# A change to a kernel

A Trainium2 kernel in Tile. Each change is traced through the code before it is run; then its result is given, and at the end why.

## The inputs

From the reference program:

~~~python
D_MODEL = 1024
BATCH = 1
SEQ = 1024
DEPTH = 1
PLE_DIM = 256
CONV_WIDTH = 512
CONV_GROUPS = 8
CONV_K = 3
N_HEADS = 8
N_KV_HEADS = 2
HEAD_DIM = 64
GROUP_SIZE = N_HEADS // N_KV_HEADS
ATTN_WIDTH = N_HEADS * HEAD_DIM
KV_WIDTH = N_KV_HEADS * HEAD_DIM
MIX_WIDTH = CONV_WIDTH + ATTN_WIDTH
N_BRANCH = 3
IN_COLS = 3 * CONV_WIDTH + ATTN_WIDTH + 2 * N_BRANCH * KV_WIDTH + N_BRANCH * N_HEADS
CMP_LEN = 32
CMP_STRIDE = 16
SEL_BLOCK = 64
N_SEL = 8
WINDOW = 512
Q_BLOCK = 128
D_FF = 2816
FFN_K = 3
ROPE_THETA = 10000.0
EPS = 1e-6
NEG = -1e30
SEL_FORCE = 1e4
kernel_name = 'hybrid_shortconv_nsa_convffn_ple'
_first_inputs = setup_inputs
_narrow_inputs = setup_inputs
~~~

The reference program's inputs, by name, type and shape:

~~~text
x: float32 [1, 1024, 1024]
p: float32 [1, 1, 1024, 256]
g_mix: float32 [1, 1024]
w_in: float32 [1, 1024, 2840]
w_conv_mix: float32 [1, 3, 512]
cmp_pe_k: float32 [1, 32, 64]
cmp_w1_k: float32 [1, 2048, 64]
cmp_w2_k: float32 [1, 64, 64]
cmp_pe_v: float32 [1, 32, 64]
cmp_w1_v: float32 [1, 2048, 64]
cmp_w2_v: float32 [1, 64, 64]
g_gn_conv: float32 [1, 512]
g_gn_attn: float32 [1, 512]
w_out: float32 [1, 1024, 1024]
g_ffn: float32 [1, 1024]
w_up: float32 [1, 1024, 5632]
w_ffn_conv: float32 [1, 3, 5632]
w_down: float32 [1, 2816, 1024]
g_ple: float32 [1, 1024]
w_ple_gate: float32 [1, 1024, 1024]
w_ple_proj: float32 [1, 256, 1024]
g_final: float32 [1024]
~~~

## The kernel

This version passes the check below. Parts that the changes do not touch are left out, as marked.

~~~python
import math
from contextlib import ExitStack
import numpy as np
import concourse.bass as bass
import concourse.tile as tile
from concourse import mybir
from concourse._compat import with_exitstack
F32 = mybir.dt.float32
F32R = mybir.dt.float32r
I32 = mybir.dt.int32
AF = mybir.ActivationFunctionType
ALU = mybir.AluOpType
AX = mybir.AxisListType
P = 128
S = 1024
D = 1024
KC = D // P
CW = 512
NH = 8
HD = 64
NG = 2
DFF = 2816
NF = DFF // P
NI = S // P
NEG = -1e30
EPS = 1e-6
SCALE = HD ** -0.5
GS = 2
V_MIX, V_FFN, V_PLE, V_FIN, V_GNC, V_GNA, V_CONV, V_FCONV = 0, 8, 16, 24, 32, 36, 40, 52
NV = 52 + 3 * 2 * NF
@with_exitstack
def hybrid_layer(ctx: ExitStack, tc: tile.TileContext, xT, pT, w_in, w_vg, w_out, w_up, w_down,
# ... lines 33 to 35 left out
    const = ctx.enter_context(tc.tile_pool(name="const", bufs=1))
    small = ctx.enter_context(tc.tile_pool(name="small", bufs=2))
    pages = ctx.enter_context(tc.tile_pool(name="pages", bufs=1))
    psum = ctx.enter_context(tc.tile_pool(name="psum", bufs=1, space=bass.MemoryType.PSUM))
    dram = ctx.enter_context(tc.tile_pool(name="dram", bufs=1, space=bass.MemoryType.DRAM))
    mix, wstack = ExitStack(), ExitStack()
    mixp = mix.enter_context(tc.tile_pool(name="mix", bufs=1, side="right"))
    wpools = [wstack.enter_context(tc.tile_pool(name="weights", bufs=1))]
    def page(shape, name, dt=F32):
        return pages.tile(shape, dt, tag="pg", name=name, bufs=NPAGE)
    def wpage(shape, name, dt=F32):
        return wpools[-1].tile(shape, dt, tag="wt", name=name, bufs=NWT)
    def bank(name):
        return psum.tile([P, 512], F32, tag="pb", name=name, bufs=NPB)
    def sbank(name):
        return psum.tile([P, 512], F32, tag="sb", name=name, bufs=8 - NPB)
    def pair(name):
        return [sbank(f"{name}_0"), bank(f"{name}_1")]
    def f32(ap):
        return ap.bitcast(F32)
    def hs(hf):
        return slice(hf * 512, hf * 512 + 512)
    vec = const.tile([P, NV], F32, name="vec")
    load(vec, vecs)
    ident = const.tile([P, P], F32, name="ident")
    same = const.tile([P, P], F32, name="same")
    ones = const.tile([P, 2], F32, name="ones")
    nc.vector.memset(ones, 1.0)
    zero = const.tile([P, 1], F32, name="zero")
    nc.vector.memset(zero, 0.0)
    eps = const.tile([P, 1], F32, name="eps")
    nc.vector.memset(eps, EPS)
    warm = const.tile([P, 1], F32, name="warm")
    nc.scalar.activation(warm, zero, AF.Copy)
    def col(k):
        return vec[:, k:k + 1]
    lo_of = ["dve"]
    def split(x, hi, lo, hi_eng="act", lo_eng=None):
        if hi_eng == "act":
            nc.scalar.activation(hi, x, AF.Copy)
        else:
            nc.vector.tensor_copy(hi, x)
        (nc.gpsimd if (lo_eng or lo_of[0]) == "pool" else nc.vector).tensor_sub(lo, x, f32(hi))
    def split_gain(x, g, hi, lo):
        nc.scalar.activation(hi, x, AF.Copy, scale=g)
        nc.vector.scalar_tensor_tensor(lo, x, g, f32(hi), op0=ALU.mult, op1=ALU.subtract)
    opool = []
    order, src_of, raw_of, parts_of, got, sent = [], {}, {}, {}, [0], [0]
    hold = {"out00", "up0"}
    with_raw = {}
    def plan(key, src, n):
        order.append(key)
        src_of[key] = (src, n)
    def fetch(upto):
        while got[0] < min(upto, len(order)) and order[got[0]] not in hold:
            key = order[got[0]]
            got[0] += 1
            src, n = src_of[key]
            if key.startswith("out"):
                raw = opool[0].tile([P, n], F32, tag="or", name=f"{key}_r", bufs=2)
            else:
                raw = wpools[-1].tile([P, n], F32, tag="wr", name=f"{key}_r", bufs=NWR)
            load(raw, src)
            raw_of[key] = raw
    def send(upto):
        fetch(upto)
        while sent[0] < min(upto, got[0]):
# ... lines 103 to 106 left out
            if key.startswith("out"):
                hi, lo = (opool[0].tile([P, n], F32R, tag="ot", name=f"{key}_{u}", bufs=4) for u in "hl")
            else:
                hi = wpage([P, n], f"{key}_h", F32R)
                lo = wpage([P, n], f"{key}_l", F32R)
            split(raw, hi, lo, lo_eng="pool" if key[:2] in POOLK else None)
            parts_of[key] = (hi, lo)
            if key in with_raw:
                with_raw[key](raw)
    def weights(key, width=P, ahead=None):
        send(order.index(key) + 1 + (AHEAD if ahead is None else ahead))
        hi, lo = parts_of.pop(key)
        n = src_of[key][1] // width
        return [[t[:, k * width:(k + 1) * width] for k in range(n)] for t in (hi, lo)]
    def mm3(ps, wh, wl, mh, ml, start, stop):
        nc.tensor.matmul(ps, wh, mh, start=start, stop=False)
        nc.tensor.matmul(ps, wh, ml, start=False, stop=False)
        nc.tensor.matmul(ps, wl, mh, start=False, stop=stop)
    def proj(w, mov, ps_of, halves=(0, 1)):
        wh, wl = w
        mh, ml = mov
        n = len(wh)
        for hf in halves:
            for k in range(n):
                mm3(ps_of(hf), wh[k], wl[k], mh[k][:, hs(hf)], ml[k][:, hs(hf)], k == 0, k == n - 1)
    def both(ps):
        return lambda hf: ps[hf]
    def each(fn, out_, ps, *more):
        for hf in range(2):
            fn(out_[:, hs(hf)], ps[hf], *[m[:, hs(hf)] for m in more])
    def sumsq(acc, x, first, name, eng=None):
        if first:
            nc.scalar.activation(acc, x, AF.Square)
        else:
            sq = page([P, x.shape[-1]], name + "sq")
            nc.scalar.activation(sq, x, AF.Square)
            (eng or nc.vector).tensor_add(acc, acc, sq)
    def rsqrt(ms, n, name, eng=None):
        v = eng or nc.vector
        f = ms.shape[-1]
        if name not in NEWTON:
            rs = small.tile([P, 32], F32, tag="rr", name=name + "rr", bufs=1)[:, 0:f]
            nc.scalar.activation(rs, ms, AF.Sqrt, bias=eps, scale=1.0 / n)
            nc.vector.reciprocal(rs, rs)
            return rs
        bits = small.tile([P, 32], I32, tag="nb", name=name + "nb", bufs=1)[:, 0:f]
        x, y = (small.tile([P, 32], F32, tag="n" + u, name=name + "n" + u, bufs=1)[:, 0:f] for u in "xy")
        t = bits.bitcast(F32)
        v.tensor_scalar(x, ms, 1.0 / n, EPS, op0=ALU.mult, op1=ALU.add)
        v.tensor_scalar(bits, x.bitcast(I32), 1, None, op0=ALU.logical_shift_right)
        v.tensor_scalar(y.bitcast(I32), bits, -1.0, float(0x5F3759DF), op0=ALU.mult, op1=ALU.add)
        for _ in range(3):
            v.tensor_mul(t, y, y)
            v.scalar_tensor_tensor(t, t, -0.5, x, op0=ALU.mult, op1=ALU.mult)
            v.scalar_tensor_tensor(y, t, 1.5, y, op0=ALU.add, op1=ALU.mult)
        return y
    def rstd_steps(res, accs, n, name, room=page, also=None):
# ... lines 164 to 166 left out
        for q, acc in enumerate(accs):
            tr = page([P, t], f"{name}tr{q}")
            nc.vector.transpose(tr, acc)
            red = page([P, f], name + "red1") if q else small.tile([P, 32], F32, tag="red", name=name + "red", bufs=1)
            nc.vector.tensor_reduce(red[:, 0:f], tr.rearrange("p (f b) -> p f b", b=32), axis=AX.X, op=ALU.add)
            reds.append(red)
        yield
        ps = bank(name + "s")
# ... lines 175 to 177 left out
        rb = room([P, t], name + "rb")
        nc.vector.transpose(rb, rs.unsqueeze(2).to_broadcast([P, f, 32]))
        res.append(rb)
        if also:
            also(rs)
        yield
    def rstd_rows(accs, n, name, also=None):
        res = []
        for _ in rstd_steps(res, accs, n, name, page, also):
            pass
        return res[0]
    def plan_in(t):
        plan(f"in{t}", w_in[t], KC * P)
# ... lines 191 to 196 left out
    for a in range(0, KC, 3):
        n = min(3, KC - a) * 280
        plan(f"vg{a}", w_vg[:, a * 280:a * 280 + n], n)
    for j in range(4):
        for t in (16 + j, 8 + j, 12 + j):
            plan_in(t)
    for part in range(2):
        for c in range(KC):
            plan(f"out{part}{c}", w_out[c][:, part * 512:part * 512 + 512], 512)
    groups = [list(range(a, min(a + GS, NF))) for a in range(0, NF, GS)]
    for n in range(len(groups) + 1):
        if n < len(groups):
# ... lines 209 to 225 left out
    for t in range(2):
        raw = wpools[-1].tile([P, KC * P], F32, tag="wr", name=f"in{t}_r", bufs=NWR)
        first.append((raw, wpage([P, KC * P], f"in{t}_h", F32R), wpage([P, KC * P], f"in{t}_l", F32R)))
        parts_of[f"in{t}"] = first[t][1:]
    got[0] = sent[0] = 2
    cut = (slice(0, 2 * P), slice(2 * P, KC * P))
    def first_load(t, u):
        load(first[t][0][:, cut[u]], w_in[t][:, cut[u]])
    def first_split(t, u):
        split(*[v[:, cut[u]] for v in first[t]], hi_eng=HE[u])
    first_load(0, 0)
    load(xts[0][:, hs(0)], xT[0][:, hs(0)])
    load(xts[0][:, hs(1)], xT[0][:, hs(1)])
    if not ORD:
        first_load(1, 0)
    load(xts[1], xT[1])
# ... lines 242 to 249 left out
    for k in range(KC):
# ... lines 251 to 254 left out
        if k == 0:
# ... lines 256 to 258 left out
            first_split(1, 0)
        else:
            split_gain(xts[k], col(V_MIX + k), h_, l_)
        if k == 1:
            first_split(0, 1)
            first_split(1, 1)
    for k in range(KC):
        sumsq(xacc, xts[k], k == 0, f"x{k}", nc.gpsimd if k in XPOOL else nc.vector)
    xm = (xh, xl)
    cosr = page([P, S], "cosr")
# ... lines 269 to 274 left out
        for (wh, wl), ps in ((wa, pa), (wb, pb)):
            for hf in range(2):
                mm3(ps[hf], wh[k], wl[k], xh[k][:, hs(hf)], xl[k][:, hs(hf)], k == 0, k == KC - 1)
    rstd = const.tile([P, NI], F32, name="rstd")
    def columns(rs):
        for g in range(4):
            sl = slice(32 * g, 32 * g + 32)
            nc.scalar.activation(rstd[sl], rs[sl, g::4], AF.Copy)
    rb = rstd_rows([xacc], D, "x", columns)
    nc.vector.tensor_mul(cosr, cosr, rb)
    nc.gpsimd.tensor_mul(sinr, sinr, rb)
    def rope_pair(pa, pb, name):
        o1, o2, m1, m2 = (page([P, S], name + q) for q in ("o1", "o2", "m1", "m2"))
        each(nc.vector.tensor_mul, o1, pa, cosr)
        each(nc.vector.tensor_mul, o2, pa, sinr)
        each(nc.vector.tensor_mul, m1, pb, sinr)
        each(nc.vector.tensor_mul, m2, pb, cosr)
        nc.vector.tensor_sub(o1, o1, m1)
        nc.vector.tensor_add(o2, o2, m2)
        h1, l1, h2, l2 = (page([P, S], name + q, F32R) for q in ("h1", "l1", "h2", "l2"))
        split(o1, h1, l1, lo_eng="pool")
        split(o2, h2, l2, lo_eng="pool")
        return [h1, h2, l1, l2]
    ks = [page([P, S], f"ks{g}", F32R) for g in range(NG)]
    kw = [mixp.tile([P, NI, 192], F32R, name=f"kw{g}") for g in range(NG)]
    comps = rope_pair(pa, pb, "k")
    for q, o in enumerate(comps):
        for g in range(NG):
            load(f32(ks[g])[32 * q:32 * q + 32, :], f32(o)[32 * g:32 * g + 32, :])
            load(f32(kw[g])[32 * q:32 * q + 32, :, 0:P],
                 f32(o)[64 + 32 * g:96 + 32 * g, :].rearrange("p (i q) -> p i q", q=P))
    LP = S + 16
    cmp_stack = ExitStack()
    cmpp = cmp_stack.enter_context(tc.tile_pool(name="cmpp", bufs=1, side="right"))
    ckb = cmpp.tile([P, 2, 64], F32, name="ckb")
    load(ckb, rope_c)
    vc = mixp.tile([64, NG, HD], F32, name="vc")
    def cmp_proj(kind):
        n = "kv"[kind] + "cmp"
        pk = pair(n)
        proj(weights(f"in{2 + kind}"), xm, both(pk))
        kv = page([P, S], n + "kv")
        each(nc.vector.tensor_mul, kv, pk, rb)
        kh = page([P, S], n + "kh", F32R)
        kl = page([P, S], n + "kl", F32R)
        split(kv, kh, kl)
        return kh, kl
    def pe_part(kind):
        n = "kv"[kind] + "cmp"
        pe = cmpp.tile([P, 16], F32, name=n + "pe")
        load(pe, c_pe[kind])
        w1s[kind] = cmpp.tile([P, HD], F32, name=n + "w1s")
        def run(raw):
            w1p = page([P, 16, HD], n + "w1p")
            nc.vector.tensor_mul(w1p, raw.rearrange("p (q d) -> p q d", d=HD), pe.unsqueeze(2).to_broadcast([P, 16, HD]))
            nc.vector.tensor_reduce(w1s[kind], w1p.rearrange("p q d -> p d q"), axis=AX.X, op=ALU.add)
        with_raw[f"c1{kind}"] = run
    w1s = [None, None]
    pe_part(0)
    pe_part(1)
    def stack(kind, kh, kl):
        n = "kv"[kind] + "cmp"
        st = []
        for q, o in enumerate((kh, kl)):
            s = cmpp.tile([P, NG, LP], F32R, tag="kst", name=f"{n}st{q}", bufs=2)
            nc.vector.tensor_copy(s[:, :, S - 1:], zero.unsqueeze(2).to_broadcast([P, NG, LP - S + 1]))
            for g in range(NG):
                load(f32(s)[0:64, g, 0:S], f32(o)[64 * g:64 * g + 64, :])
                load(f32(s)[64:128, g, 0:S - 1], f32(o)[64 * g:64 * g + 64, 1:])
            st.append(s)
        return st
    def compress(kind, st):
        n = "kv"[kind] + "cmp"
        w1h, w1l = weights(f"c1{kind}", width=16 * HD)
        ph = bank(n + "h")
        for q in range(16):
# ... lines 351 to 355 left out
        bias = cmpp.tile([64, 1], F32, tag="b", name=n + "b")
        nc.vector.tensor_copy(bias, pbias[0:64, 0:1])
        hid = cmpp.tile([64, P], F32, tag="hid", name=n + "hid")
        nc.scalar.activation(hid, ph[0:64, 0:P], AF.Silu, bias=bias)
        hh = cmpp.tile([64, P], F32R, tag="hh", name=n + "hh")
        hl = cmpp.tile([64, P], F32R, tag="hl", name=n + "hl")
        split(hid, hh, hl, lo_eng="dve")
        w2 = cmpp.tile([64, 2 * P], F32, tag="w2", name=n + "w2")
        load(w2, c_w2[kind])
        w2h = cmpp.tile([64, 2 * P], F32R, tag="w2h", name=n + "w2h")
        w2l = cmpp.tile([64, 2 * P], F32R, tag="w2l", name=n + "w2l")
        split(w2, w2h, w2l, lo_eng="dve")
        po = bank(n + "o")
        if kind == 0:
# ... lines 370 to 372 left out
            ta = cmpp.tile([P, NG, 64], F32, name="kca")
            tb = ckb
            nc.vector.tensor_mul(ta, po[:, 0:P].rearrange("p (g c) -> p g c", g=NG),
                                 ckb[:, 0:1, :].to_broadcast([P, NG, 64]))
            nc.vector.tensor_mul(tb, po[:, P:2 * P].rearrange("p (g c) -> p g c", g=NG),
                                 ckb[:, 1:2, :].to_broadcast([P, NG, 64]))
            nc.vector.tensor_add(ta, ta, tb)
            kch = cmpp.tile([P, NG, 64], F32R, name="kch")
            kcl = cmpp.tile([P, NG, 64], F32R, name="kcl")
            split(ta, kch, kcl, lo_eng="dve")
            for g in range(NG):
                for o, r in ((kch, slice(0, 64)), (kcl, slice(64, 128))):
                    nc.scalar.activation(kw[g][r, :, P:192], f32(o)[r, g:g + 1, :].to_broadcast([64, NI, 64]),
                                         AF.Copy)
        else:
            for g in range(NG):
                mm3(po[0:64, g * 64:(g + 1) * 64], hh[:, g * 64:(g + 1) * 64], hl[:, g * 64:(g + 1) * 64],
                    w2h[:, 0:64], w2l[:, 0:64], True, True)
            nc.vector.tensor_copy(vc, po[0:64, 0:P].rearrange("p (g d) -> p g d", g=NG))
    qd = dram.tile([P, NG, 4, S], F32, name="qd")
    def queries(g, between=None):
        ps = []
        for q in range(2):
            t = pair(f"q{g}{q}")
            proj(weights(f"in{4 + 2 * g + q}"), xm, both(t))
            ps.append(t)
            if between and q == 0:
                between()
        parts = rope_pair(ps[0], ps[1], f"q{g}")
        send(sent[0] + 2)
        for q, o in enumerate(parts):
            load(qd[32 * q:32 * q + 32, g].rearrange("r a t -> a r t"), f32(o))
# ... lines 405 to 408 left out
    vst = stack(1, *vc_parts)
    queries(1, lambda: compress(1, vst))
    cmp_stack.close()
    halves = mix.enter_context(tc.tile_pool(name="halves", bufs=1, side="right"))
    def half(shape, name, dt=F32):
        return halves.tile(shape, dt, tag="hp", name=name, bufs=NHALF)
    vsw = [page([P, 4, 256], f"vsw{k}") for k in range(2)]
    gates = mixp.tile([P, NI, NH, 3], F32, name="gates")
# ... lines 417 to 421 left out
    for i in range(NI):
        sl = slice(i * P, (i + 1) * P)
        pv = bank(f"pv{i}")
        for k in range(KC):
            mm3(pv[:, 0:280], xh[k][:, sl], xl[k][:, sl], wvh[k], wvl[k], k == 0, k == KC - 1)
        nc.scalar.activation(vsw[i // 4][:, i % 4, :], pv[:, 0:256], AF.Copy, scale=rstd[:, i:i + 1])
        nc.scalar.activation(gates[:, i], pv[:, 256:280].rearrange("p (h b) -> p h b", b=3), AF.Sigmoid,
                             scale=rstd[:, i:i + 1])
    class Block:
        pass
    def q_load(i):
# ... lines 433 to 441 left out
        b.stat = mixp.tile([P, 11, NH], F32, bufs=2, tag="stat", name=f"stat{i}")
# ... lines 443 to 445 left out
    wm = mixp.tile([P, 640], F32, name="wm")
    load(wm, wmask)
    cm = mixp.tile([P, NI, 64], F32, name="cm")
    load(cm, cmask)
    c01 = mixp.tile([P, 64], F32, name="c01")
    load(c01, cones)
    tk = mixp.tile([P, 2, 4, 16], F32, name="tk")
    load(tk, topk)
    def bc(ap, n):
        return ap.unsqueeze(2).to_broadcast([P, ap.shape[1], n])
    def evac(out_, in_):
        nc.scalar.activation(out_, in_, AF.Copy)
    def score(b, ps, h, segs):
        for c0, n, k in segs:
            nc.tensor.matmul(ps[:, c0:c0 + n], b.qa[:, h, :], k, start=True, stop=False)
            nc.tensor.matmul(ps[:, c0:c0 + n], b.qb[:, h, :], k, start=False, stop=True)
    def factor(b, den, rec, branch, name):
        nc.vector.reciprocal(rec, den)
        cx = half([P, 4, NG, 64], f"{name}f{b.i}")
        for g in range(NG):
            nc.gpsimd.tensor_mul(cx[:, :, g, :], bc(rec[:, 4 * g:4 * g + 4], 64),
                                 bc(gates[:, b.i, 4 * g:4 * g + 4, branch], 64))
        return cx
    def nearest(b):
        i = b.i
        b.nw = nw = min(i + 1, 5)
        b.j0 = i + 1 - nw
        b.sc = mixp.tile([P, NH, 64], F32, bufs=2, tag="sc", name=f"sc{i}")
        b.pw = []
        b.rest = (nw - 1) * P if nw * P + 64 > 512 else 0
        n0 = (nw - 1) * P - b.rest
        n = n0 + P
        two = 2 if 2 * n + 128 <= 512 else 1
        for h in range(0, NH, two):
            ps = sbank(f"wl{i}_{h}")
            for k in range(two):
                g = (h + k) // 4
                c = k * (n + 64)
                score(b, ps, h + k, ([(c, n0, kw[g][:, b.j0:i, 0:P])] if n0 else []) + [(c + n0, 192, kw[g][:, i, :])])
            for k in range(two):
                if i == seq[0]:
                    w = spare[(h + k) // 2][:, (h + k) % 2, :]
                else:
                    w = probs.tile([P, 640], F32, tag="pw", name=f"pw{i}_{h + k}", bufs=NPW)
                c = k * (n + 64)
                acc = b.M_T if b.rest else b.M_W
                nc.vector.tensor_tensor_reduce(out=w[:, b.rest:b.rest + n], in0=ps[:, c:c + n], in1=wm[:, 640 - n:],
                                               op0=ALU.add, op1=ALU.min, scale=-SCALE, scalar=3e38,
                                               accum_out=acc[:, h + k:h + k + 1])
                b.pw.append(w)
                if not b.rest:
                    soft(b, h + k)
            v = ps[:, 0:two * (n + 64)].rearrange("p (k c) -> p k c", k=two)[:, :, n:]
            nc.vector.tensor_add(b.sc[:, h:h + two, :], v, cm[:, i:i + 1, :].to_broadcast([P, two, 64]))
            yield
    def soft(b, h):
        w = b.pw[h]
        nc.scalar.activation(w[:, :b.nw * P], w[:, :b.nw * P], AF.Exp, bias=b.M_W[:, h:h + 1], scale=-1.0,
                             accum_out=b.D_W[:, h:h + 1])
    def choose(b):
        i, sc = b.i, b.sc
        nc.vector.tensor_reduce(b.M_C, sc, axis=AX.X, op=ALU.max)
        yield
        nc.gpsimd.tensor_sub(sc, sc, bc(b.M_C, 64))
        yield
        nc.scalar.activation(sc, sc, AF.Exp, scale=SCALE)
        if i == 0:
            nc.vector.tensor_mul(sc, sc, c01[:, None, :].to_broadcast([P, NH, 64]))
        yield
        nc.vector.tensor_reduce(b.D_C, sc, axis=AX.X, op=ALU.add)
        if i == 0:
            nc.vector.tensor_scalar(b.D_C, b.D_C, 1e-30, None, op0=ALU.max)
        nc.vector.reciprocal(b.R_C, b.D_C)
        yield
        nc.gpsimd.tensor_mul(sc, sc, bc(b.R_C, 64))
        b.bias = None
        yield
        if i >= 4:
            imp = mixp.tile([P, NG, 64], F32, bufs=2, tag="imp", name=f"imp{i}")
            nc.vector.tensor_reduce(imp, sc.rearrange("p (g a) c -> p g c a", g=NG), axis=AX.X, op=ALU.add)
            s3 = mixp.tile([P, NG, 16], F32, bufs=2, tag="s3", name=f"s3{i}")
            iv = imp.rearrange("p g (n u) -> p g n u", u=4)
            nc.vector.tensor_reduce(s3, iv[:, :, :, 0:3], axis=AX.X, op=ALU.add)
            nc.vector.scalar_tensor_tensor(s3, iv[:, :, :, 3], 0.5, s3, op0=ALU.mult, op1=ALU.add)
            nc.vector.scalar_tensor_tensor(s3[:, :, 1:], iv[:, :, 0:15, 3], 0.5, s3[:, :, 1:], op0=ALU.mult,
                                           op1=ALU.add)
            nc.vector.tensor_mul(s3, s3, tk[:, 0, i - 4:i - 3, :].to_broadcast([P, NG, 16]))
            nc.vector.tensor_add(s3, s3, tk[:, 1, i - 4:i - 3, :].to_broadcast([P, NG, 16]))
            bias = b.bias = mixp.tile([P, NG, 16], F32, bufs=2, tag="selb", name=f"selb{i}")
            for g in range(NG):
                m8 = mixp.tile([P, 8], F32, bufs=2, tag="m8", name=f"m8{i}{g}")
                nc.vector.max(m8, s3[:, g, :])
                nc.vector.match_replace(out=bias[:, g, :], in_to_replace=m8, in_values=s3[:, g, :], imm_value=-3e38)
            nc.vector.tensor_scalar(bias, bias, -3e38, NEG, op0=ALU.not_equal, op1=ALU.mult)
        nc.gpsimd.tensor_mul(sc, sc, bc(gates[:, i, :, 0], 64))
        yield
    def window(b):
        i = b.i
        n = b.rest
        late = []
        for h in range(NH):
            if n:
                ps = sbank(f"w{i}_{h}")
                score(b, ps, h, [(0, n, kw[h // 4][:, b.j0:i, 0:P])])
                nc.vector.tensor_tensor_reduce(out=b.pw[h][:, :n], in0=ps[:, :n], in1=wm[:, 512 - n:512],
                                               op0=ALU.add, op1=ALU.min, scale=-SCALE, scalar=b.M_T[:, h:h + 1],
                                               accum_out=b.M_W[:, h:h + 1])
                late.append(h)
                if len(late) > LAGW:
                    soft(b, late.pop(0))
            yield
        for h in late:
            soft(b, h)
        b.cw = factor(b, b.D_W, b.C_W, 2, "w")
        yield
    def selected(b):
        i = b.i
        nk = (i + 1) * P
        b.ps = []
        if i > 4 and MK:
            mk = page([P, NG, nk - 512], f"mk{i}")
            nc.gpsimd.tensor_copy(mk[:, :, 0:nk - 640].rearrange("p g (n k) -> p g n k", k=64),
                                  b.bias[:, :, 8:2 * i].unsqueeze(3).to_broadcast([P, NG, 2 * i - 8, 64]))
            nc.gpsimd.tensor_copy(mk[:, :, nk - 640:], wm[:, None, 512:640].to_broadcast([P, NG, P]))
        def soft(h):
            w = b.ps[h]
            nc.scalar.activation(w[:, :nk], w[:, :nk], AF.Exp, bias=b.M_S[:, h:h + 1], scale=-1.0,
                                 accum_out=b.D_S[:, h:h + 1])
        for h in range(NH):
            g = h // 4
            w = page([P, S], f"ps{i}_{h}") if i >= 4 or i == seq[0] else probs.tile([P, 640], F32, tag="pw", name=f"ps{i}_{h}", bufs=NPW)
            m = [3e38, 0.0]
            n0 = i * P
            def part(c0, c1, in_, add, view):
                done = c1 == nk
                acc = (b.M_S if done else b.M_T if m[1] % 2 == 0 else b.M_U)[:, h:h + 1]
                nc.vector.tensor_tensor_reduce(out=view(w[:, c0:c1]), in0=view(in_), in1=add, op0=ALU.add, op1=ALU.min,
                                               scale=-SCALE, scalar=m[0], accum_out=acc)
                m[0] = acc
                m[1] += 1
            for c0 in range(0, nk, 512):
                c1 = min(c0 + 512, nk)
                ps = sbank(f"s{i}_{h}_{c0}")
                score(b, ps, h, [(0, c1 - c0, ks[g][:, c0:c1])])
                if b.bias is None:
                    part(c0, c1, ps[:, 0:c1 - c0], wm[:, 640 - nk:], lambda t: t)
                    continue
                if i > 4 and MK and c0:
                    part(c0, c1, ps[:, 0:c1 - c0], mk[:, g, :], lambda t: t)
                    continue
                e = min(c1, n0)
                if e > c0:
                    part(c0, e, ps[:, 0:e - c0], bc(b.bias[:, g, c0 // 64:e // 64], 64),
                         lambda t: t.rearrange("p (n k) -> p n k", k=64))
                if c1 > e:
                    part(e, c1, ps[:, e - c0:c1 - c0], wm[:, 512:640], lambda t: t)
            b.ps.append(w)
            if h >= LAGS:
                soft(h - LAGS)
            yield
        for h in range(NH - LAGS, NH):
            soft(h)
        b.cs = factor(b, b.D_S, b.C_S, 1, "s")
        yield
    def block_out(b, probs, nblk, vals, name):
        py = b.py = bank(f"{name}y{b.i}")
        todo = []
        def product():
            n, pts = todo.pop(0)
            for g in range(NG):
                nc.tensor.matmul(py[64 * g:64 * g + 64, :], vals(n, g), pts[g], start=n == 0, stop=n == nblk - 1)
        for n in range(nblk):
            pts = []
            for g in range(NG):
# ... lines 620 to 622 left out
                st = half([P, 512], f"{name}{b.i}p{n}{g}")
                (nc.vector.tensor_copy if (2 * n + g) % 8 in EV else evac)(st, pt)
                pts.append(st)
            todo.append((n, pts))
# ... lines 627 to 631 left out
    def scaled(b, py, c, name):
        cb = bank(f"{name}c{b.i}")
        for a in range(4):
            nc.tensor.transpose(cb[:, a * P:(a + 1) * P], c[:, a].rearrange("p g d -> p (g d)"), ident)
        cs = half([P, 512], f"{name}s{b.i}")
        evac(cs, cb)
        nc.vector.tensor_mul(cs, py, cs)
        return cs
    def values(b):
        i, j0 = b.i, b.j0
        yield from block_out(b, b.pw, b.nw,
                             lambda n, g: vsw[(j0 + n) // 4][:, (j0 + n) % 4, P + 64 * g:P + 64 * g + 64], "w")
        pw = b.py
        cts = []
        for g in range(NG):
# ... lines 647 to 652 left out
        yield
        b.y = scaled(b, pw, b.cw, "w")
        py = bank(f"cy{i}")
        for g in range(NG):
# ... lines 657 to 659 left out
    def finish(b):
        yield from block_out(b, b.ps, b.i + 1, lambda n, g: vsw[n // 4][:, n % 4, 64 * g:64 * g + 64], "s")
        ys = scaled(b, b.py, b.cs, "s")
        for a in range(4):
            sl = slice(a * P, (a + 1) * P)
            nc.gpsimd.tensor_add(ya[a][:, b.tok], b.y[:, sl], ys[:, sl])
        yield
    def merge(*gens):
        todo = sorted((lo + (hi - lo) * k / n, q, gen) for q, (gen, n, lo, hi) in enumerate(gens) for k in range(n))
        for _, _, gen in todo:
            next(gen, None)
        for gen, *_ in gens:
            for _ in gen:
                pass
    def conv_out():
        for c in range(KC):
# ... lines 676 to 678 left out
            for hf in range(2):
                po = bank(f"oc{c}{hf}")
                proj(w, (ch, cl), lambda _: po, (hf,))
                v = half([P, 512], f"ov{c}{hf}")
                nc.vector.tensor_mul(v, po, crb[:, hs(hf)])
                nc.gpsimd.tensor_add(t[:, hs(hf)], v, t[:, hs(hf)])
                if hf == 0:
                    yield
            hx.append(t)
            yield
    def some(gen, n):
        for _ in range(n):
            next(gen, None)
            yield
    rb2 = page([P, S], "rb2")
    nc.gpsimd.tensor_mul(rb2, rb, rb)
    yc = []
    cacc = page([P, S], "cacc")
    for j in range(4):
        pc = pair(f"cc{j}")
        proj(weights(f"in{16 + j}"), xm, both(pc))
        c1 = page([P, S], f"c1{j}")
        each(nc.vector.tensor_mul, c1, pc, rb2)
        px = pair(f"cx{j}")
        proj(weights(f"in{8 + j}"), xm, both(px))
        z = page([P, S + 2], f"z{j}")
        nc.vector.memset(z[:, 0:2], 0.0)
        each(nc.vector.tensor_mul, z[:, 2:], px, c1)
        y = page([P, S], f"yc{j}")
        nc.vector.tensor_scalar(y, z[:, 0:S], col(V_CONV + 3 * j), None, op0=ALU.mult)
        nc.vector.scalar_tensor_tensor(y, z[:, 1:S + 1], col(V_CONV + 3 * j + 1), y, op0=ALU.mult, op1=ALU.add)
        nc.vector.scalar_tensor_tensor(y, z[:, 2:S + 2], col(V_CONV + 3 * j + 2), y, op0=ALU.mult, op1=ALU.add)
        nc.gpsimd.tensor_mul(y, y, rb)
        if j == JQ:
            cur = q_load(seq[0])
        if j == 3:
            send(len(order[:order.index("in15") + 1]))
            spare = [wpage([P, 2, 512], f"spare{k}") for k in range(4)]
            for gen in (nearest(cur), choose(cur), window(cur)):
                for _ in gen:
                    pass
        pb = [bank(f"cb{j}_{u}") for u in range(2)] if j in CB else pair(f"cb{j}")
        proj(weights(f"in{12 + j}"), xm, both(pb))
        each(nc.vector.tensor_mul, y, pb, y)
        yc.append(y)
        sumsq(cacc, y, j == 0, f"yc{j}", nc.gpsimd)
    wstack.close()
    pstack = ExitStack()
    opool.append(ctx.enter_context(tc.tile_pool(name="outw", bufs=1)))
    probs = pstack.enter_context(tc.tile_pool(name="probs", bufs=1))
    ya = [page([P, S], f"ya{a}") for a in range(4)]
    hx, ah, al = [], [], []
    fill = conv_out()
    for n, i in enumerate(seq):
        nxt = q_load(seq[n + 1]) if n + 1 < NI else None
        if i == 2:
            ch = [page([P, S], f"ych{k}", F32R) for k in range(4)]
            cl = [page([P, S], f"ycl{k}", F32R) for k in range(4)]
            for k in range(4):
                split_gain(yc[k], col(V_GNC + k), ch[k], cl[k])
            hold.discard("out00")
        more = FILL.get(i, (0, 0))
        merge((selected(cur), 9, 0, 1), (values(cur), min(i + 1, 5) + 3, 0, 1), (some(fill, more[0]), more[0], 0, 1))
        if i == CN:
            crb = rstd_rows([cacc], CW, "cn")
        gens = [(finish(cur), i + 3, 0, 1), (some(fill, more[1]), more[1], 0, 1)]
        if nxt:
            gens = [(nearest(nxt), 4 if nxt.i > 2 else 8, 0, R1), (choose(nxt), 6, R1, R2), (window(nxt), 9, R1, R3)] + gens
        merge(*gens)
        cur = nxt
    for _ in fill:
        pass
    aacc = page([P, S], "aacc")
    for a in range(4):
        ah.append(page([P, S], f"yah{a}", F32R))
        al.append(page([P, S], f"yal{a}", F32R))
        split_gain(ya[a], col(V_GNA + a), ah[a], al[a])
        sumsq(aacc, ya[a], a == 0, f"ya{a}", nc.gpsimd if a in APOOL else None)
    pstack.close()
    mix.close()
    ffn = ctx.enter_context(tc.tile_pool(name="ffn", bufs=1))
    wpools.append(ctx.enter_context(tc.tile_pool(name="weights2", bufs=1)))
    hold.clear()
    h, nh, nl = [], [], []
    facc = page([P, S], "facc")
    for c in range(KC):
        hc = ffn.tile([P, S], F32, name=f"h{c}")
# ... lines 766 to 770 left out
        for hf, po in enumerate(pos):
            nc.vector.tensor_mul(hc[:, hs(hf)], po, arb[:, hs(hf)])
            (nc.gpsimd if hf in HPOOL else nc.vector).tensor_add(hc[:, hs(hf)], hc[:, hs(hf)], hx[c][:, hs(hf)])
        h.append(hc)
        a, b = page([P, S], f"nh{c}", F32R), page([P, S], f"nl{c}", F32R)
        split_gain(hc, col(V_FFN + c), a, b)
        nh.append(a)
        nl.append(b)
        sumsq(facc, hc, c == 0, f"f{c}", nc.gpsimd if c in FPOOL else None)
    lo_of[0] = "pool"
    frb = []
    acts = {}
    def up(j):
        uv = []
        for part in range(2):
            t = 2 * j + part
            pu = pair(f"u{t}")
            proj(weights(f"up{t}"), (nh, nl), both(pu))
            if not frb:
                frb.append(rstd_rows([facc], D, "fn"))
            xe = page([P, S + 2], f"xe{t}")
# ... lines 792 to 795 left out
            nc.vector.tensor_scalar(u, xe[:, 0:S], col(tap), None, op0=ALU.mult)
            nc.vector.scalar_tensor_tensor(u, xe[:, 1:S + 1], col(tap + 1), u, op0=ALU.mult, op1=ALU.add)
            nc.vector.scalar_tensor_tensor(u, xe[:, 2:S + 2], col(tap + 2), u, op0=ALU.mult, op1=ALU.add)
            uv.append(u)
        nc.scalar.activation(uv[0], uv[0], AF.Silu)
        nc.gpsimd.tensor_mul(uv[1], uv[0], uv[1])
        a = page([P, S], f"ah{j}", F32R)
        b = page([P, S], f"al{j}", F32R)
        split(uv[1], a, b, lo_eng="dve")
        acts[j] = (a, b)
    def down(js, after=None):
        ws = [weights(f"down{j}") for j in js]
        for c in range(KC):
            for hf in range(2):
                pd = bank(f"d{js[0]}_{c}{hf}")
                for (wh, wl), j in zip(ws, js):
                    mm3(pd, wh[c], wl[c], acts[j][0][:, hs(hf)], acts[j][1][:, hs(hf)], j == js[0], j == js[-1])
                nc.vector.tensor_add(h[c][:, hs(hf)], pd, h[c][:, hs(hf)])
            if after:
                after(c)
# ... lines 816 to 821 left out
    for k in range(2):
        raw = wpools[-1].tile([P, S], F32, tag="wr", name=f"ptr{k}", bufs=NWR)
# ... lines 824 to 830 left out
    for q in range(2):
        raw = wpools[-1].tile([P, 8 * P], F32, tag="wr", name=f"ppr{q}", bufs=NWR)
# ... lines 833 to 841 left out
    def to_gate(c):
        a, b = page([P, S], f"gh{c}", F32R), page([P, S], f"gl{c}", F32R)
        split_gain(h[c], col(V_PLE + c), a, b)
        gh.append(a)
        gl.append(b)
        sumsq(gacc, h[c], c == 0, f"g{c}", nc.gpsimd if c < NPOOL else None)
    down(groups[-1], to_gate)
    lo_of[0] = "dve"
# ... lines 850 to 853 left out
    def final(acc):
        res = []
        yield from rstd_steps(res, [acc], D, "on")
        for k in range(KC):
            o = h[k][:, 0:LAST]
            if k in POOLF:
                nc.gpsimd.tensor_mul(o, o, res[0])
            else:
                nc.vector.scalar_tensor_tensor(o, o, col(V_FIN + k), res[0], op0=ALU.mult, op1=ALU.mult)
            load(out[k], o)
            yield
    grb, hT = [], {}
    acc = page([P, LAST], "oacc")
    for c in range(KC):
        ws = (wpp[c], weights(f"pg{c}"))
        for u, sl in enumerate((slice(0, 512), slice(512, LAST))):
# ... lines 870 to 873 left out
            for ps, (wh, wl), (mh, ml) in ((pp, ws[0], (pth, ptl)), (pg, ws[1], (gh, gl))):
                for k in range(len(wh)):
                    mm3(ps, wh[k], wl[k], mh[k][:, sl], ml[k][:, sl], k == 0, k == len(wh) - 1)
            if not grb:
                grb.append(rstd_rows([gacc], D, "gn", columns))
            sg = page([P, n], "sg" + name)
# ... lines 880 to 885 left out
        if c in POOLF:
            nc.scalar.activation(o, o, AF.Copy, scale=col(V_FIN + c))
        if c in TURN:
            i = late[TURN.index(c)]
# ... lines 890 to 897 left out
    load(gfin, g_fin)
    nxt = list(NXT)
    def more():
        for _ in range(nxt.pop(0) if nxt else 0):
            next(done, None)
    gt, yt, ot = ({i: page([P, D], f"{n}{i}") for i in late} for n in ("gt", "yt", "ot"))
    sqs = small.tile([P, 2 * 4], F32, tag="sqs", name="sqs", bufs=1)
    pieces = {(i, q): [(q * 512, 512)] for i in late for q in range(2)}
    pieces[late[-1], 1] = [(512 + a, 512 // ENDS) for a in range(0, 512, 512 // ENDS)]
    def product(ps, i, mov, w, c0, n, ks, k0, k1):
        for k in ks:
            wh, wl = w(k, c0, n)
            mm3(ps, mov[0][k][:, toks[i]], mov[1][k][:, toks[i]], wh, wl, k == k0, k == k1)
    def w_proj(k, c0, n):
        q, c = c0 // 512, c0 % 512 // P
        return [t.rearrange("p (c k n) -> p k c n", k=2, n=P)[:, k, c:c + n // P, :] for t in wppt[q]]
    def w_gate(k, c0, n):
        o = (k % 2) * 512 + c0 % 512
        return [t[0][:, o:o + n] for t in wgt[c0 // 512, k // 2]]
    def gated(i, c0, n, pp, pg, last):
        cs = slice(c0, c0 + n)
        g, y = gt[i][:, cs], hT[i][:, cs]
        nc.scalar.activation(g, pg, AF.Sigmoid, scale=rstd[:, i:i + 1])
        if last:
            nc.scalar.activation(warm, g[:, 0:1], AF.Sqrt)
# ... lines 923 to 927 left out
        if (i, c0) in SQV:
            nc.vector.tensor_tensor_reduce(out=z, in0=y, in1=y, op0=ALU.mult, op1=ALU.add, scale=1.0, scalar=0.0,
                                           accum_out=sq[:, u:u + 1])
        else:
            nc.scalar.activation(z, y, AF.Square, accum_out=sq[:, u:u + 1])
        (nc.gpsimd if (i, c0) in YP else nc.vector).tensor_mul(y, y, gfin[:, cs])
        return u + 1
    def norm(i, n, m):
        sq = sqs[:, 4 * (i - late[0]):4 * (i - late[0]) + 4]
        rs = small.tile([P, 1], F32, tag="osum", name=f"osum{i}", bufs=1)
        nc.vector.tensor_reduce(rs, sq[:, 0:n], axis=AX.X, op=ALU.add)
        rs = rsqrt(rs, D, f"o{i}")
        a, b = slice(0, m), slice(m, D)
        nc.vector.tensor_scalar(ot[i][:, a], hT[i][:, a], rs, None, op0=ALU.mult)
        load(out2[:, i - late[0], a], ot[i][:, a])
        nc.scalar.activation(ot[i][:, b], hT[i][:, b], AF.Copy, scale=rs)
        load(out2[:, i - late[0], b], ot[i][:, b])
    wgt, used = {}, {}
# ... lines 946 to 959 left out
    for i in late:
        for c0, n in pieces[i, 1]:
            pp, pg = sbank(f"pl{i}{c0}")[:, 0:n], bank(f"gl{i}{c0}")[:, 0:n]
            product(pp, i, (pth, ptl), w_proj, c0, n, range(2), 0, 1)
            product(pg, i, (gh, gl), w_gate, c0, n, range(KC), 0, KC - 1)
            used[i] = gated(i, c0, n, pp, pg, (i, c0, n) == (late[-1], *pieces[i, 1][-1]))
            more()
            if i in EARLY and c0 + n == D:
                norm(i, used[i], SPL[i == late[-1]])
    for i in late:
        if i not in EARLY:
            norm(i, used[i], SPL[i == late[-1]])
    for _ in done:
        pass
LAST = 768
OUT2 = (P, (S - LAST) // P, D)
ORD = 0
XPOOL = ()
NPOOL = 6
FPOOL = (1, 3, 5)
MK = 1
JQ = 2
CB = (3,)
CN = 4
NXT = (1, 1, 1, 1, 1, 1, 2, 3)
POOLK = ('up',)
APOOL = ()
HPOOL = ()
HE = ("dve", "act")
POOLF = (0, 1, 2, 4, 5, 6)
TURN = (2, 4)
ENDS = 2
SPL = (512, 512)
YP = ((7, 512), (7, 768))
EARLY = (6,)
NEWTON = ("cn", "o6")
SQV = ((7, 768),)
LAGS, LAGW = 1, 1
EV = (1, 4)
R1, R2, R3 = 0.3, 0.8, 0.8
FILL = {2: (1, 2), 1: (2, 3), 0: (3, 3)}
NPB, NPAGE, NWR, NWT, NPW, NHALF, AHEAD = 4, 29, 2, 8, 14, 8, 3
_NAMES = ["xT", "pT", "w_in", "w_vg", "w_out", "w_up", "w_down", "w_pg", "w_pt", "w_pp", "g_fin", "c_w1", "c_pe", "c_w2",
          "vecs", "rope", "rope_c", "wmask", "cmask", "cones", "topk", "eye"]
def _tables():
    f = np.float32
    inv = (f(10000.0) ** (-np.arange(0, HD, 2, dtype=f) / f(HD))).astype(f)
    pos = np.arange(S, dtype=f)
    ang = pos[None, :] * inv[:, None]
    rope = np.stack([np.tile(np.cos(ang), (4, 1)), np.tile(np.sin(ang), (4, 1))]).astype(f)
    cend = np.arange(64, dtype=f) * f(16) + f(31)
    ac = cend[None, :] * np.concatenate([inv, inv])[:, None]
    sign = np.where(np.arange(HD) < 32, -1.0, 1.0).astype(f)[:, None]
    rope_c = np.tile(np.stack([np.cos(ac), np.sin(ac) * sign], axis=1), (2, 1, 1)).astype(f)
    q = np.arange(P)[:, None]
    k = np.arange(P)[None, :]
    wm = np.zeros((P, 640), f)
    wm[:, 0:P] = np.where(k > q, 0.0, NEG)
    wm[:, 512:] = np.where(k <= q, 0.0, NEG)
    t = np.arange(S).reshape(NI, P)
    c = np.arange(64)
    ok = (c[None, None, :] * 16 + 31 <= t[:, :, None]) & (c < 63)
    cm = np.where(ok, 0.0, NEG).astype(f).transpose(1, 0, 2)
    cones = ok[0].astype(f)
    n = np.arange(16)
    tt = t[4:, :, None]
    valid = n * 64 <= tt
    cur = tt // 64
    forced = (n == 0) | (n == cur) | (n == cur - 1)
    add = np.where(valid, np.where(forced, 1e4, 0.0), NEG)
    topk = np.stack([valid.astype(f), add.astype(f)]).transpose(2, 0, 1, 3)
    return {"rope": rope, "rope_c": rope_c, "wmask": wm, "cmask": cm, "cones": cones, "topk": topk,
            "eye": np.stack([np.eye(P, dtype=f), np.tile(np.eye(32, dtype=f), (4, 4))])}
def _layout(x, p, g_mix, w_in, w_conv_mix, cmp_pe_k, cmp_w1_k, cmp_w2_k, cmp_pe_v, cmp_w1_v, cmp_w2_v,
# ... lines 1034 to 1039 left out
    def tiles(w, cols):
        nk = w.shape[0] // P
        w = w[:, cols].reshape(nk, P, len(cols) // P, P)
        return w.transpose(2, 1, 0, 3).reshape(-1, P, nk * P)
    wi = a(w_in)[0]
    q0 = 3 * CW
# ... lines 1046 to 1072 left out
    o["g_fin"] = np.tile(a(g_final)[None, :], (P, 1))
# ... lines 1074 to 1083 left out
    def pv(v):
        return a(v).reshape(-1, P).T
# ... lines 1086 to 1091 left out
def kernel(**inputs):
# ... lines 1093 to 1097 left out
    for name in _NAMES:
        v = np.ascontiguousarray(o[name])
        arrays[f"in_{name}_dram"] = v
        args.append(nc.dram_tensor(f"in_{name}_dram", v.shape, mybir.dt.from_np(v.dtype), kind="ExternalInput").ap())
    for k, shape in enumerate(((KC, P, LAST), (P, (S - LAST) // P, D))):
        args.append(nc.dram_tensor(f"out_{k}_dram", shape, F32, kind="ExternalOutput").ap())
# ... lines 1104 to 1106 left out
    got = np.empty((S, KC, P), np.float32)
# ... lines 1108 to 1111 left out
~~~

## The check

Each version is built for the chip and then run in the instruction-level simulator with its race detector on. The run must end, and the outputs must be finite and agree with the reference within bounds. A version can fail by a data race, a semaphore race, a deadlock, NaN or inf, wrong values, a read of memory that it has not written, or a refusal by the build. The simulator fills memory that was never written with NaN and refuses most reads of bytes that still belong to an earlier tile. Tile gives a tile its slot at its first write; tiles of one tag take their slots in the order in which the code first writes them, while other ready work may be reordered; a deadlock over slots is found when the kernel is built.

## Change 1, to the kernel above

~~~diff
--- before.py
+++ after.py
@@ -472,16 +472,21 @@
         b.j0 = i + 1 - nw
         b.sc = mixp.tile([P, NH, 64], F32, bufs=2, tag="sc", name=f"sc{i}")
         b.pw = []
-        b.rest = (nw - 1) * P if nw * P + 64 > 512 else 0
-        n0 = (nw - 1) * P - b.rest
-        n = n0 + P
+        gap = i in GAP
+        b.rest = (nw - 1 - gap) * P if nw * P + 64 > 512 else 0
+        n0 = 0 if gap else (nw - 1) * P - b.rest
+        n = n0 + P + gap * P
         two = 2 if 2 * n + 128 <= 512 else 1
         for h in range(0, NH, two):
             ps = sbank(f"wl{i}_{h}")
             for k in range(two):
                 g = (h + k) // 4
                 c = k * (n + 64)
-                score(b, ps, h + k, ([(c, n0, kw[g][:, b.j0:i, 0:P])] if n0 else []) + [(c + n0, 192, kw[g][:, i, :])])
+                if gap:
+                    score(b, ps, h, [(0, 320, kw[g].rearrange("p i c -> p (i c)")[:, 192 * (i - 1):192 * i + P])])
+                else:
+                    score(b, ps, h + k,
+                          ([(c, n0, kw[g][:, b.j0:i, 0:P])] if n0 else []) + [(c + n0, 192, kw[g][:, i, :])])
             for k in range(two):
                 if i == seq[0]:
                     w = spare[(h + k) // 2][:, (h + k) % 2, :]
@@ -489,13 +494,19 @@
                     w = probs.tile([P, 640], F32, tag="pw", name=f"pw{i}_{h + k}", bufs=NPW)
                 c = k * (n + 64)
                 acc = b.M_T if b.rest else b.M_W
-                nc.vector.tensor_tensor_reduce(out=w[:, b.rest:b.rest + n], in0=ps[:, c:c + n], in1=wm[:, 640 - n:],
-                                               op0=ALU.add, op1=ALU.min, scale=-SCALE, scalar=3e38,
+                o, m, a = w[:, b.rest:b.rest + n], wm[:, 640 - n:], ps[:, c:c + n]
+                if gap:
+                    o, m = (t.rearrange("p (u k) -> p u k", k=P) for t in (o, m))
+                    a = ps[:, 0:384].rearrange("p (u k) -> p u k", k=192)[:, :, 0:P]
+                nc.vector.tensor_tensor_reduce(out=o, in0=a, in1=m, op0=ALU.add, op1=ALU.min, scale=-SCALE, scalar=3e38,
                                                accum_out=acc[:, h + k:h + k + 1])
                 b.pw.append(w)
                 if not b.rest:
                     soft(b, h + k)
-            v = ps[:, 0:two * (n + 64)].rearrange("p (k c) -> p k c", k=two)[:, :, n:]
+            if gap:
+                v = ps[:, None, P:192]
+            else:
+                v = ps[:, 0:two * (n + 64)].rearrange("p (k c) -> p k c", k=two)[:, :, n:]
             nc.vector.tensor_add(b.sc[:, h:h + two, :], v, cm[:, i:i + 1, :].to_broadcast([P, two, 64]))
             yield
     def soft(b, h):
@@ -743,7 +754,7 @@
             crb = rstd_rows([cacc], CW, "cn")
         gens = [(finish(cur), i + 3, 0, 1), (some(fill, more[1]), more[1], 0, 1)]
         if nxt:
-            gens = [(nearest(nxt), 4 if nxt.i > 2 else 8, 0, R1), (choose(nxt), 6, R1, R2), (window(nxt), 9, R1, R3)] + gens
+            gens = [(nearest(nxt), 4 if nxt.i > 2 and nxt.i not in GAP else 8, 0, R1), (choose(nxt), 6, R1, R2), (window(nxt), 9, R1, R3)] + gens
         merge(*gens)
         cur = nxt
     for _ in fill:
@@ -994,6 +1005,7 @@
 EARLY = (6,)
 NEWTON = ("cn", "o6")
 SQV = ((7, 768),)
+GAP = (1, 3, 4, 5, 6, 7)
 LAGS, LAGW = 1, 1
 EV = (1, 4)
 R1, R2, R3 = 0.3, 0.8, 0.8
~~~

### Trace

1. The diff, hunk by hunk.
   - `nearest`, sizes: `gap = i in GAP` alters `b.rest`, `n0`, `n` and therefore `two`.
   - `nearest`, scores: for a gap block, one `score` segment of 320 columns reads a flat view of `kw[g]` into an `sb` bank.
   - `nearest`, reduce: operands `o`, `m`, `a` of `tensor_tensor_reduce` become 3-D views for a gap block.
   - `nearest`, `v`: compressed scores come from `ps[:, None, P:192]`.
   - Main loop: the step count handed to `merge` is 8 for gap blocks.
   - Constants: `GAP = (1, 3, 4, 5, 6, 7)`. No pool, tag or buffer count changes. No hunk touches `window`, `soft`, `selected` or `values`.

2. Sizes by hand.
   - i = 0: no gap, nw = 1, rest 0, n0 = 0, n = 128, two = 2 as before.
   - i = 1: nw = 2, 2*128+64 = 320, so rest 0. n = 0+128+128 = 256 and 2*256+128 = 640, so two = 1.
   - i = 2: no gap, nw = 3, 448 columns, rest 0, n = 384, two = 1 as before.
   - i = 3: nw = 4, 576 > 512, rest = (4-1-1)*128 = 256, n = 256, two = 1.
   - i = 4 to 7: nw = 5, rest = (5-1-1)*128 = 384, n = 256, two = 1.
   - In each case rest + n = nw*128, so the probability row is partitioned with no hole. The old values of rest were 384 for i = 3 and 512 for i >= 4.

3. Does the flat read of `kw[g]` hit the right keys? The tile is `[P, NI, 192]`, with 128 window keys and then 64 compressed keys per block. The slice from `192 * (i - 1)` to `192 * i + P` is 320 wide: window keys of block i-1, the compressed keys stored in block i-1, window keys of block i. For i = 1 it starts at 0; for i = 7 it ends at 1472 of 1536, in bounds. The compressed part is written for every block by the copy `kw[g][r, :, P:192]` broadcast over NI, so block i-1's copy equals block i's. The window part comes from the loads of `comps`. Since two = 1, `h` and `h + k` agree. The output `ps[:, 0:320]` is 1280 bytes, inside one 2 KiB bank. This hunk is sound.

4. Are the reduce operands consistent? `a` is `ps[:, 0:384]` viewed as two groups of 192 and cut to 128: columns 0 to 127 and 192 to 319, all written; 320 to 383 are dropped from the view. `o` is `w[:, rest:rest + 256]` as (2, 128). `m` is `wm[:, 384:640]` as (2, 128): zeros for block i-1 and the causal triangle for block i. Shapes agree, and only one tensor input is in PSUM, within the VectorE limit in the Trainium skill's "PSUM — Partial Sum Buffer". For i = 3 the row ends at 512, which fits a 512-wide `spare` row, should `seq[0]` be 3; the definition of `seq` is left out. The result goes to `M_T` when rest is nonzero, otherwise to `M_W` followed by `soft`, as `window` expects.

5. Compressed scores: `ps[:, None, P:192]` is (P, 1, 64), the columns between the two key groups. It matches `b.sc[:, h:h + 1, :]` and the broadcast of `cm`. The `merge` count 8 equals the eight yields of a gap block; extra yields would in any case be drained by the final loop of `merge`. These two hunks hold.

6. Who consumes `b.rest`? `window` does, with `n = b.rest` and the unchanged line `score(b, ps, h, [(0, n, kw[h // 4][:, b.j0:i, 0:P])])`. Do n columns equal the moving operand's columns?
   - i = 3: j0 = 0, so the slice `0:3` is 3*128 = 384 columns, while the output `ps[:, 0:256]` has 256.
   - i = 4: j0 = 0, slice `0:4` is 512 columns against `ps[:, 0:384]`.
   - i = 7: j0 = 3, slice `3:7` is 512 against 384.
   
   Before the change the counts were 384 against 384 and 512 against 512. The slice still runs up to block i-1, which `nearest` now handles, while `n` was shortened by one block. Nothing printed narrows the slice; `score` passes `k` unaltered to `nc.tensor.matmul` beside `ps[:, c0:c0 + n]`.

7. Is such a matmul legal? "TensorE: Matmul & The Clock Gate" in the Trainium skill describes `lhsT.T @ rhs`, fed one column of `rhs` per cycle, with results emerging one column at a time. An output access pattern with 128 fewer elements than the moving operand therefore does not describe that product. The Trainium skill does not say which builder check reports it; a shape comparison when the instruction is made is the natural place. Any order in `seq` that reaches blocks 3 to 7 meets it.

8. Would the result be right if a builder accepted it by keeping only the first n columns? For i >= 4 those would be blocks i-4 to i-2, the correct keys. The mask in the same function is `wm[:, 512 - n:512]`. With n = 384 that is `wm[:, 128:512]`, which `_tables` leaves all zero; the lower edge of the window, `np.where(k > q, 0.0, NEG)`, lies in columns 0 to 127 and is no longer read. Block i-4 would be attended in full, so keys beyond the 512-token window enter `D_W` and the sums. That is a second, independent fault, of wrong values, for i = 4 to 7.

9. Remaining places. `M_T` is written in `nearest` and read as `scalar` in `window`, the same handover as before; Tile orders the accesses. The `sb` banks are taken through the same `sbank` calls, eight per gap block, each released after its reduce and `v` add, so no cycle over slots arises from the printed lines. `values` still reads `b.pw` in nw blocks of 128; the lines left out of `block_out` do not bear on the finding.

10. Weighing. `nearest` is consistent in itself, but `window` was left with the old key range and the old mask offset. The mismatch of 512 against 384 columns (384 against 256 at i = 3) arises while instructions are created, before any simulated value exists, on every schedule; the lost window mask ranks behind it. The forecast is a refusal by the build over the matmul's operand shapes, with wrong values as the fallback.

Verdict before the run: the build refuses it (chance of passing: 2 in 100).

### Result

The version was refused by the build.

~~~text
AssertionError: matmul output free dimension mismatch: expected 384 (rhs free dimension), but got 256
  line 1117, in kernel: hybrid_layer(tc, *args)
  line 729, in hybrid_layer: for _ in gen:
  line 560, in window: score(b, ps, h, [(0, n, kw[h // 4][:, b.j0:i, 0:P])])
  line 460, in score: nc.tensor.matmul(ps[:, c0:c0 + n], b.qa[:, h, :], k, start=True, stop=False)
~~~

## Trying a fix

Step 6 found it: 384 is the rhs, `kw[h // 4][:, b.j0:i, 0:P]`, and 256 the output `ps[:, 0:n]`, both at i = 3. Keys must end at `b.j0 + n // P`; step 8's mask must start at `640 - b.nw * P`.

~~~diff
--- before.py
+++ after.py
@@ -558,6 +558,7 @@
             if n:
                 ps = sbank(f"w{i}_{h}")
-                score(b, ps, h, [(0, n, kw[h // 4][:, b.j0:i, 0:P])])
-                nc.vector.tensor_tensor_reduce(out=b.pw[h][:, :n], in0=ps[:, :n], in1=wm[:, 512 - n:512],
+                score(b, ps, h, [(0, n, kw[h // 4][:, b.j0:b.j0 + n // P, 0:P])])
+                m0 = 640 - b.nw * P
+                nc.vector.tensor_tensor_reduce(out=b.pw[h][:, :n], in0=ps[:, :n], in1=wm[:, m0:m0 + n],
                                                op0=ALU.add, op1=ALU.min, scale=-SCALE, scalar=b.M_T[:, h:h + 1],
                                                accum_out=b.M_W[:, h:h + 1])
~~~

The key counts become 256 against 256 at i = 3 and 384 against 384 at i = 4 to 7. The mask becomes `wm[:, 128:384]`, all zero, and `wm[:, 0:384]`, which restores the lower window edge. No tile or buffer is added. What remains is the unexercised flat view of `kw[g]`, the split reduce views and the eight-step merge, whose slot order could still fail; each recounts well. Chance of passing: 89 in 100.

The patched version passed the check.

The pass confirms the two edits together, in build and simulation; the patched version was not run on a chip. The patch cures the fault for the check and gives up nothing: `GAP` keeps all six blocks. The key slice answers the refusal. The mask line rests on the arithmetic of step 8, since no run tried either edit alone. The flat view and the split reduce views passed with them. They were not wholly unexercised: the refused build had already drained `nearest` for block 3 before it reached `window`, so it had accepted their shapes there.

## Why change 1 failed

The deciding rule comes from the message: outside DoubleRow mode, a matmul's output free dimension must equal that of its moving operand. The first `score` call in `window` breaks it, in the loop that drains `window(cur)` for `seq[0]`. Before the change, `b.rest` was either 0 or (nw - 1) * P, the width of blocks j0 to i-1, so wherever `window` scored, both sides agreed.

On a chip. The build refuses this version, so no program exists and nothing reaches a chip.

The trace in hindsight. Step 6 decided it, with the sizes at i = 3. Step 7 left the reporting check to a guess; the message settles it as a shape assertion inside the `matmul` call. Step 4 noted that `seq` is left out; the sizes show that `seq[0]` is 3. The second fault of step 8, the lost window edge, was never run on its own. Recounted, it holds for i = 4 to 7.

To carry over. When a change moves one block of work from one function to another through a shared size such as `b.rest`, check in the untouched consumer every slice and mask offset that was derived from that size's old meaning.
